# A change to a kernel

A Trainium2 kernel in raw Bass for eight cores. Each change is traced through the code before it is run; then its result is given, and at the end why.

## The inputs

From the reference program:

~~~python
D_MODEL = 1024
BATCH = 1
SEQ = 1024
DEPTH = 1
CHUNK = 64
RMS_EPS = 1e-6
LN_EPS = 1e-5
D_FF = 2816
DN_HEADS = 8
DN_DK = 128
DN_DV = 128
DN_CONV = 4
DN_QK = DN_HEADS * DN_DK
DN_V = DN_HEADS * DN_DV
GM_GROUPS = 8
GM_WIDTH = 1024
GM_CH = GM_WIDTH // GM_GROUPS
GM_CHUNK = 128
D_IN = 2 * DN_QK + 2 * DN_V + 2 * DN_HEADS + 2 * GM_WIDTH + 2 * D_MODEL
kernel_name = "hybrid_deltanet_gmlp_macaron"
_drawn_inputs = setup_inputs
def setup_inputs(seed: int = 0) -> dict:
    key = jax.random.key(seed)
    ks = iter(jax.random.split(key, 32))
    f32 = jnp.float32
    def dense(shape, fan_in):
        return jax.random.normal(next(ks), shape, f32) * (fan_in ** -0.5)
    def gain(shape):
        return 1.0 + 0.05 * jax.random.normal(next(ks), shape, f32)
    L = DEPTH
    x = jax.random.normal(next(ks), (BATCH, SEQ, D_MODEL), f32)
    ffn1_norm_w = gain((L, D_MODEL))
    ffn1_w_gate = dense((L, D_MODEL, D_FF), D_MODEL)
    ffn1_w_up = dense((L, D_MODEL, D_FF), D_MODEL)
    ffn1_w_down = dense((L, D_FF, D_MODEL), D_FF)
    mix_norm_w = gain((L, D_MODEL))
    w_in = dense((L, D_MODEL, D_IN), D_MODEL)
    dn_conv_w = dense((L, DN_CONV, 2 * DN_QK + DN_V), DN_CONV)
    dn_a_log = jnp.log(jax.random.uniform(next(ks), (L, DN_HEADS), f32, 1.0, 16.0))
    dt = jnp.exp(jax.random.uniform(next(ks), (L, DN_HEADS), f32, np.log(1e-3), np.log(1e-1)))
    dn_dt_bias = dt + jnp.log(-jnp.expm1(-dt))
    dn_out_norm_w = gain((L, DN_DV))
    dn_w_o = dense((L, DN_V, D_MODEL), DN_V)
    sgu_norm_w = gain((L, GM_WIDTH))
    sgu_norm_b = 0.02 * jax.random.normal(next(ks), (L, GM_WIDTH), f32)
    sgu_w_s = 0.5 * dense((L, GM_GROUPS, GM_CHUNK, GM_CHUNK), GM_CHUNK)
    sgu_b = gain((L, GM_GROUPS, GM_CHUNK))
    gmlp_w_o = dense((L, GM_WIDTH, D_MODEL), GM_WIDTH)
    w_out = dense((L, D_MODEL, D_MODEL), D_MODEL)
    ffn2_norm_w = gain((L, D_MODEL))
    ffn2_w_gate = dense((L, D_MODEL, D_FF), D_MODEL)
    ffn2_w_up = dense((L, D_MODEL, D_FF), D_MODEL)
    ffn2_w_down = dense((L, D_FF, D_MODEL), D_FF)
    final_norm_w = gain((D_MODEL,))
    return {"x": x, "ffn1_norm_w": ffn1_norm_w, "ffn1_w_gate": ffn1_w_gate, "ffn1_w_up": ffn1_w_up,
            "ffn1_w_down": ffn1_w_down, "mix_norm_w": mix_norm_w, "w_in": w_in, "dn_conv_w": dn_conv_w,
            "dn_a_log": dn_a_log, "dn_dt_bias": dn_dt_bias, "dn_out_norm_w": dn_out_norm_w,
            "dn_w_o": dn_w_o, "sgu_norm_w": sgu_norm_w, "sgu_norm_b": sgu_norm_b, "sgu_w_s": sgu_w_s,
            "sgu_b": sgu_b, "gmlp_w_o": gmlp_w_o, "w_out": w_out, "ffn2_norm_w": ffn2_norm_w,
            "ffn2_w_gate": ffn2_w_gate, "ffn2_w_up": ffn2_w_up, "ffn2_w_down": ffn2_w_down,
            "final_norm_w": final_norm_w}
def setup_inputs(seed=0):
    import zlib
    import numpy as np
    out = dict(_drawn_inputs(seed))
    spreads = {}
    factors = {'dn_out_norm_w': 3.534,
     'sgu_norm_w': 8.0,
     'sgu_norm_b': 32.94,
     'sgu_b': 3.664,
     'ffn2_norm_w': 3.222}
    for name, (base, spread) in spreads.items():
        noise = np.random.default_rng([zlib.crc32(name.encode()), seed]).standard_normal(out[name].shape)
        drawn = base * np.exp(spread * noise) if base else spread * noise
        out[name] = __import__('jax').numpy.asarray(drawn.astype(out[name].dtype))
    for name, factor in factors.items():
        out[name] = (out[name] * factor).astype(out[name].dtype)
    return out
~~~

## The kernel

This version passes the check below. Parts that the changes do not touch are left out, as marked.

~~~python
import concourse.bass as bass
import numpy as np
from concourse import mybir
from contextlib import ExitStack
P = 128
CORES = 8
SEQ = 1024
OWN = SEQ // CORES
HALVES = 2
HALF = SEQ // HALVES
D = 1024
DT = D // P
# ... lines 13 to 15 left out
HEADS = 8
TAPS = 4
C = 128
NCH = HALF // C
HG = 4
AB = 64
LANE_A = 32
B32 = 32
BLK = 512
NB = D // BLK
# ... lines 26 to 29 left out
LATE = 3
# ... lines 31 to 34 left out
V_N1, V_NM, V_N2, V_DT, V_AL, V_SBIAS, V_CW = 0, 8, 16, 24, 25, 26, 34
# ... lines 36 to 45 left out
        self.units, self.kts, self.at = [], [], {}
# ... lines 47 to 51 left out
        self.at[kind, p, i, g] = x
# ... lines 53 to 67 left out
        for kind, after in (("abT", 1), ("cum", 2)) + ((("xs", 1), ("xd", 3)) if p == 0 else ()):
# ... lines 69 to 96 left out
def spread_over(pieces, chunks, stages, chunk_weights):
# ... lines 98 to 100 left out
    scale = sum(map(cost, pieces)) / sum(weights)
# ... lines 102 to 109 left out
def build(nc, x, vec, cst, w_gate1, w_up1, w_down1, w_q, w_k, w_v, w_ba, w_mix, w_yb, w_ya, w_out, w_gu2, w_dn2,
# ... lines 111 to 120 left out
    with ctx:
        KB = 1024
        here = [(nc.sbuf_base + 63) // 64 * 64]
        def region(size):
            at = here[0]
            here[0] += (size + 31) // 32 * 32
            return at
        def tile(name, shape, dt, at):
            return nc.alloc_sbuf_tensor_at(name, shape, dt, offset=at)
        def new(name, shape, dt=f32):
            return tile(name, shape, dt, region(int(np.prod(shape[1:])) * 4))
        XH_AT, XL_AT, HH_AT, HL_AT, H_AT, K_AT, V_AT = (region(16 * KB) for _ in range(7))
        half = [P, DT, HALF]
        xh, xl = tile("xh", half, f32r, XH_AT), tile("xl", half, f32r, XL_AT)
        hh, hl = tile("hh", half, f32r, HH_AT), tile("hl", half, f32r, HL_AT)
        h = tile("h", half, f32, H_AT)
        kf, vf = tile("kf", half, f32, K_AT), tile("vf", half, f32, V_AT)
# ... lines 138 to 146 stand in the diff
        e_at = [DN_AT + 4 * KB]
        def tail_tile(name, dt):
            e_at[0] += 4 * KB
            assert e_at[0] <= DN_AT + DN_SIZE
            return tile(name, [P, DT * P], dt, e_at[0] - 4 * KB)
# ... lines 152 to 163 left out
            b = raw_of[n][0]
            seen[b] = seen.get(b, 0) + 1
            raw_fills.append(seen[b])
        GATE_AT = here[0]
# ... lines 168 to 174 stand in the diff
        st, bnst, consts, a_rate = new("st", [P, 16]), new("bnst", [P, 16]), new("consts", [P, 8]), new("a_rate", [P, 8])
        assert here[0] <= nc.sbuf_usable_end, (here[0], nc.sbuf_usable_end)
        def over(name, key, shape):
            return tile(name, shape, f32, DN_AT + dn_offset[key])
        dn_offset, o_ = {}, 0
        for key, t in dn.items():
            dn_offset[key] = o_
            o_ += int(np.prod(t.shape[1:])) * 4
        ab_z, ab_y, ab_t = (over(n, (k, 0), [P, HALF]) for n, k in (("ab_z", "X"), ("ab_y", "D"), ("ab_t", "AT")))
# ... lines 184 to 186 left out
        qf = tile("qf", [P, HEADS, OWN], f32, HH_AT)
        gv, gu, go = (tile(n, own, f32, HH_AT + 4 * KB * (j + 1)) for j, n in enumerate(("gv", "gu", "go")))
# ... lines 189 to 203 left out
        aux = [ctx.enter_context(nc.psum_tensor(f"aux{s}", [P, HALF], f32)) for s in range(4)]
        bank = {(g, n): aux[2 * g + n][:, :].rearrange("p (h i) -> p h i", h=HG) for g in range(2) for n in range(2)}
        bankc = {(g, n): aux[2 * g + n][:, 0:HG * B32].rearrange("p (h i) -> p h i", h=HG) for g in range(2) for n in range(2)}
        bank64 = {(g, n): aux[2 * g + n][:, 0:HG * 2 * B32].rearrange("p (h i) -> p h i", h=HG)
                  for g in range(2) for n in range(2)}
        bankt = {g: aux[2 * g][:, HALF // 2:HALF // 2 + HG * B32].rearrange("p (h i) -> p h i", h=HG) for g in range(2)}
        quad = [slice(B32 * b, B32 * b + B32) for b in range(P // B32)]
        def sem(name):
            return ctx.enter_context(nc.semaphore(name))
        w_loaded = [sem(f"w_loaded{s}") for s in range(RAW_RING_E)]
# ... lines 214 to 220 stand in the diff
        cv = {n: sem(f"conv_{n}") for n in ("in", "step", "done", "silu")}
# ... lines 222 to 229 stand in the diff
        tl = {n: sem(f"tail_{n}") for n in (
            "o_sq", "o_var", "o_root", "o_inv", "o_n", "on", "oT", "oh", "ol", "ya", "m", "mT", "mh", "ml", "h2", "n2_sq",
            "n2_var", "n2_root", "n2_inv", "h2T", "x2h", "x2l", "silu", "hid", "hidT", "hh", "hl", "h3", "nf_sq", "nf_var",
            "nf_sum", "nf_root", "nf_inv", "out")}
# ... lines 234 to 268 left out
        L2_Q = 2 * HEADS
        def dv(c, g):
            return 2 * c + g + 1
        def bc_mid(t, n):
            return t.unsqueeze(1).to_broadcast([P, n, t.shape[-1]])
        def bc_row(t, w):
            return t.unsqueeze(2).to_broadcast([P, t.shape[-1], w])
# ... lines 276 to 281 stand in the diff
            return slice((c % NCH) * C, (c % NCH) * C + C)
        LAST = 2 * NCH - 1
        lane = slice(LANE_A, LANE_A + HEADS)
        def l2_batch(p, b):
            return [(p * HEADS + hd, hd) for hd in range(HG * b, HG * b + HG)]
# ... lines 287 to 327 left out
        def _(sp):
            sp.dma_start(vecs[:, :], vec).then_inc(vec_in, 16)
# ... lines 330 to 387 left out
        def _(act):
            A = nc.scalar.activation
            done = [0]
            def splits(through):
                while done[0] <= min(through, len(plan.kts) - 1):
# ... lines 393 to 397 left out
                    A(his[b][:, 0:w], raws[r][:, 0:w], ACT.Copy).then_inc(w_hi_done, 1)
# ... lines 399 to 401 left out
            def square(i, k):
                if k:
                    act.wait_ge(nm["added"], DT * i + k)
                A(sq[:, :], h[:, k, :], ACT.Square).then_inc(nm["sq"], 1)
            def root(i, source, ready=None):
                act.wait_ge(*(ready or (nm["sums"], (i + 1) // 2 + 1)))
                A(col[i][:, 0:NCH], source[:, 0:NCH], ACT.Sqrt, bias=consts[:, 0:1], scale=1.0 / D).then_inc(nm["root"], 1)
            def broadcast(i, source, ready=None):
                act.wait_ge(*(ready or (nm["bc"], (i + 1) // 2 + 1)))
                A(rstd[i % 2][:, :], source[:, :], ACT.Copy).then_inc(nm["rstd"], 1)
            def ffn_piece(u):
# ... lines 413 to 416 left out
                elif u.kind == "up":
                    act.wait_ge(ff["prod"], ffi(u) + 1)
                    A(hh[:, u.i - sum(FF_GROUPS[:u.g]), :], up_s[:, :], ACT.Copy).then_inc(ff["hi"], 1)
                elif u.g == len(FF_GROUPS) - 1:
                    i = 2 * u.p + 1
                    act.wait_ge(ff["down"], dni(u) + 1)
                    A(xh[:, u.i, :], h[:, u.i, :], ACT.Copy, scale=vecs[:, V_NM + u.i:V_NM + u.i + 1]).then_inc(nm["hi"], 1)
                    square(i, u.i)
            def l2_inverse(batch):
                for e, j in batch:
                    act.wait_ge(l2["sum"], e + 1)
                    A(aux[j % HG][:, :], aux[j % HG][:, :], ACT.Ln, bias=consts[:, 2:3]).then_inc(l2["ln"], 1)
                for e, j in batch:
                    act.wait_ge(l2["ln"], e + 1)
                    A(aux[j % HG][:, :], aux[j % HG][:, :], ACT.Exp, scale=-0.5).then_inc(l2["inv"], 1)
            def l2_square(e, t, w):
                act.wait_ge(cv["silu"], conv_index[w] + 1)
                if e >= 2:
                    act.wait_ge(l2["sum"], e - 1)
                A((gate_s, up_s)[e % 2][:, :], t, ACT.Square).then_inc(l2["sq"], 1)
# ... lines 437 to 449 stand in the diff
                    a = acc[u.u % NACC]
                    if at == ("k", 1):
                        root(2 * p + 1, aux[0])
                    if u.kind == "ab":
                        broadcast(2 * p + 1, aux[0])
# ... lines 455 to 458 left out
                    if u.kind == "cum":
                        act.wait_ge(ab["gv"], 2 * p + 2)
                        A(eg[:, :], a[:, 0:NCH * HEADS], ACT.Exp).then_inc(ab["gact"], 1)
                        A(gl[:, :], a[:, NCH * HEADS:2 * NCH * HEADS], ACT.Exp).then_inc(ab["gact"], 1)
                        A(kd[:, :], kd[:, :], ACT.Exp).then_inc(ab["gact"], 1)
# ... lines 464 to 468 left out
                    if p == 0 and at == ("v", HEADS - 1):
                        act.wait_ge(acc_done, u.u + 1)
                        for k in range(DT):
                            act.wait_ge(x_in[1][k // (DT // 2)], 16)
                            A(xh[:, k, :], h[:, k, :], ACT.Copy, scale=vecs[:, V_N1 + k:V_N1 + k + 1]).then_inc(nm["hi"], 1)
# ... lines 474 to 483 left out
                    if at == ("k", 3):
                        beta_decay(p)
                    if at == ("k", 5):
                        l2_inverse(l2_batch(p, 0))
# ... lines 488 to 502 stand in the diff
                            last = A(dn["Xc", g][quad[b], :, :], bankc[g, 1][quad[b], :, :], ACT.Copy)
                        last.then_inc(ds["X5"], 1)
                    elif s == "u5":
                        act.wait_ge(ds["T"], (c * 5 + 4) * 2 + g + 1)
                        for b, q in enumerate(quad):
                            A(dn["TT", g][q, :, q], dn["TTc", g][q, :, :], ACT.Copy)
                        for b in range(2):
                            A(dn["Tf", g][quad[b], :, quad[b]], dn["Tc", g][quad[b], :, :], ACT.Copy)
                        act.wait_ge(ds["u5"], dv(c, g))
                        A(dn["TT", g][quad[0], :, quad[1]], bankc[g, 0][quad[0], :, :], ACT.Copy, scale=-1.0)
# ... lines 513 to 520 stand in the diff
                        A(dn["X6", g][64:128, :, :], bank64[g, 1][64:128, :, :], ACT.Copy).then_inc(ds["X6"], 1)
# ... lines 522 to 527 stand in the diff
                    if s < len(u.slots) - 1:
                        return
                rc = col[3][:, NCH - 1:NCH]
                o = slice(BLK * u.i, BLK * u.i + BLK)
                if u.kind in PROJ:
                    act.wait_ge(acc_done, u.u + 1)
                    dst = {"gv": gv, "gu": gu, "go": go, "ga": ga, "gb": gb}[u.kind]
                    f = {"gv": ACT.Gelu, "gu": ACT.Gelu, "go": ACT.Silu}.get(u.kind, ACT.Sigmoid)
                    A(dst[:, o], acc[u.u % NACC][:, :], f, scale=rc).then_inc(pr["act"], 1)
# ... lines 537 to 539 left out
                elif u.kind == "q" and u.i % HG == HG - 1:
# ... lines 541 to 545 left out
                    A((up_s, total)[b][:, :], t, ACT.Square).then_inc(l2["sq"], 1)
                elif u.kind == "qs" and u.i == NB - 1:
                    for b in range(NB):
                        t = acc[U["qs", 0, b, 0].u % NACC]
                        act.wait_ge(acc_done, U["qs", 0, b, 0].u + 1)
                        A(t[:, :], t[:, :], ACT.Ln, bias=consts[:, 2:3]).then_inc(l2["ln"], 1)
                    for b in range(NB):
                        t = acc[U["qs", 0, b, 0].u % NACC]
                        act.wait_ge(l2["ln"], L2_Q + b + 1)
                        A(t[:, :], t[:, :], ACT.Exp, scale=-0.5, bias=consts[:, 3:4]).then_inc(l2["inv"], 1)
                elif u.kind == "hT":
                    act.wait_ge(acc_done, u.u + 1)
                    A(ht[:, o], acc[u.u % NACC][:, :], ACT.Copy).then_inc(pr["hT"], 1)
# ... lines 559 to 562 left out
                if u.kind == "gu" and u.i == 0:
                    act.wait_ge(pr["var"], 1)
                    A(st[:, 2:3], st[:, 1:2], ACT.Sqrt, bias=consts[:, 1:2]).then_inc(pr["root"], 1)
            act.wait_ge(setup, 6)
            act.wait_ge(vec_in, 16)
            for k in range(DT):
                act.wait_ge(x_in[0][k], 16)
                A(xh[:, k, :], h[:, k, :], ACT.Copy, scale=vecs[:, V_N1 + k:V_N1 + k + 1]).then_inc(nm["hi"], 1)
# ... lines 571 to 595 left out
            for g in range(2):
                act.wait_ge(tl["o_var"], g + 1)
                A(st[:, 4 + HG * g:4 + HG * g + HG], st[:, 4 + HG * g:4 + HG * g + HG], ACT.Sqrt, bias=consts[:, 0:1],
                  scale=1.0 / P).then_inc(tl["o_root"], 1)
# ... lines 600 to 607 left out
            def tail_piece(u, s):
# ... lines 609 to 615 left out
                if (u, s) in h2_flips:
                    g = h2_flips[u, s]
                    act.wait_ge(tl["h2T"], g + 1)
                    for k in range(HG * g, HG * g + HG):
                        A(x2h[:, k, :], bank[g, 0][:, k % HG, :], ACT.Copy,
                          scale=vecs[:, V_N2 + k:V_N2 + k + 1]).then_inc(tl["x2h"], 1)
# ... lines 622 to 648 left out
        def _(dve):
            TT, TS, STT = nc.vector.tensor_tensor, nc.vector.tensor_scalar, nc.vector.scalar_tensor_tensor
            mult, add, sub = ALU.mult, ALU.add, ALU.subtract
# ... lines 652 to 663 left out
            def low(i, k, vcol):
                dve.wait_ge(nm["hi"], DT * i + k + 1)
                STT(xl[:, k, :], h[:, k, :], vecs[:, vcol + k:vcol + k + 1], xh[:, k, :].bitcast(f32), mult, sub)\
                    .then_inc(nm["ready"], 1)
# ... lines 668 to 688 left out
            def ffn_piece(u):
# ... lines 690 to 706 left out
                else:
# ... lines 708 to 711 left out
                    STT(h[:, u.i, :], a[:, :], 0.5, h[:, u.i, :], mult, add).then_inc(ff["down"], 1)
# ... lines 713 to 722 left out
            def conv(u):
# ... lines 724 to 726 left out
                dst = {"k": kf, "v": vf, "q": qf}[u.kind][:, u.i, :]
# ... lines 728 to 730 left out
                if u.p == 0 and conv_index[u]:
                    dve.wait_ge(pad, 2 + conv_index[u])
                src = conv_late if u in late else conv_in
                if u.kind == "q":
                    TT(src[:, 0:n + TAPS - 1], a[:, first:], rstd[1][:, first:], mult).then_inc(cv["in"], 1)
                else:
                    if u.p:
                        nc.vector.tensor_copy(src[:, 0:TAPS - 1], halo[:, row - HEADS, 0:TAPS - 1]).then_inc(pad, 1)
                    TT(src[:, TAPS - 1:TAPS - 1 + n], a[:, :], rstd[1][:, :], mult).then_inc(cv["in"], 1)
                    if u.p:
                        dve.wait_ge(pad, 2 + 2 * HEADS + row - HEADS + 1)
                dve.wait_ge(cv["in"], conv_index[u] + 1)
                tap = V_CW + row * TAPS
                step(TS(dst, src[:, TAPS - 1:TAPS - 1 + n], vecs[:, tap + TAPS - 1:tap + TAPS], None, mult))
                for j in range(TAPS - 2, -1, -1):
                    ins = STT(dst, src[:, j:j + n], vecs[:, tap + j:tap + j + 1], dst, mult, add)
                    if j:
                        step(ins)
                ins.then_inc(cv["done"], 1)
                if u.p == 0:
                    nc.vector.tensor_copy(halo[:, row - HEADS, 0:TAPS - 1], conv_in[:, n:n + TAPS - 1]).then_inc(pad, 1)
            def l2_scale(batch, t):
# ... lines 753 to 761 stand in the diff
                    nc.vector.memset(la[:, :], 0.0).then_inc(pad, 1)
                    dve.wait_ge(pad, 2)
                for u in kv[p]:
                    at = u.kind, u.i
                    a = acc[u.u % NACC]
                    if at == ("k", 1):
                        inverse(2 * p + 1)
                    if u.kind == "xs":
                        inverse(2)
# ... lines 771 to 791 stand in the diff
                            TT(ab_z[0:AB, :], acc[w.u % NACC][0:AB, :], rstd[1][0:AB, :], mult).then_inc(ab["z"], 1)
                        elif w in conv_index:
                            conv(w)
                    if u.slots:
# ... lines 796 to 806 stand in the diff
                    if at == ("v", 6 if p == 0 else HEADS - LATE - 1):
                        l2_scale(l2_batch(p, 1), lambda j: kf[:, j, :])
            def block_mask(n, part=slice(0, P)):
                return blocks[part, n, :].unsqueeze(1).to_broadcast([part.stop - part.start, HG, B32])
            def flat(t):
# ... lines 812 to 827 stand in the diff
                        dve.wait_ge(cv["done"], conv_index[U["v", c // NCH, last_v, 0]] + 1)
                        if c == 0:
                            dve.wait_ge(pad, 2 + 2 * HEADS)
                    for g, B in both:
                        dve.wait_ge(ds["tk"], dv(c, g))
                        TT(B("Ktm"), bank[g, 0], cols(kd, g, c), mult).then_inc(ds["Kd"], 1)
                elif s == "kk":
# ... lines 835 to 853 stand in the diff
                            last = TT(dn["TTc", g][q, :, :], dn["NT", g][q, :, q], block_mask(1, q), mult)
                        last.then_inc(ds["L0"], 1)
                    for g, B in both:
                        dve.wait_ge(ds["L0"], dv(c, g))
                        TT(B("TTc"), block_mask(0), B("TTc"), sub).then_inc(ds["TT"], 1)
                    for g, B in both:
                        dve.wait_ge(ds["TT"], c * 10 + g + 1)
                        nc.vector.transpose(flat(dn["Tc", g]), flat(dn["TTc", g])).then_inc(ds["T"], 1)
                elif s == "KS":
# ... lines 863 to 868 stand in the diff
                        dve.wait_ge(ds["V"], dv(c, g))
                        TT(B("V"), B("V"), B("X"), sub).then_inc(ds["Rr"], 1)
                elif s[:2] == "xp":
                    l = int(s[2])
                    for g, B in both:
                        dve.wait_ge(ds["xp"], (c * 4 + l - 1) * 2 + g + 1)
                        TT(B("Xc"), bankc[g, 1], block_mask(1 + l), mult).then_inc(ds["X"], 1)
                elif s[:2] == "up":
                    l = int(s[2])
                    for g, B in both:
                        dve.wait_ge(ds["up"], (c * 4 + l - 1) * 2 + g + 1)
                        dve.wait_ge(ds["T"], (c * 5 + l - 1) * 2 + g + 1)
                        TT(B("TTc"), B("TTc"), bankc[g, 0], sub).then_inc(ds["TT"], 1)
# ... lines 882 to 901 stand in the diff
                if s is not None:
                    ahead(u.slots[s])
                    if s < len(u.slots) - 1:
                        return
                o = slice(BLK * u.i, BLK * u.i + BLK)
                a = acc[u.u % NACC]
                a_h = a[:, :].rearrange("p (h i) -> p h i", h=HG)
                if u.kind == "qs" and u.i == NB - 1:
                    for b in range(NB):
                        t = qf[:, heads(b), :].rearrange("p h i -> p (h i)")
                        dve.wait_ge(l2["inv"], L2_Q + b + 1)
                        TT(t, t, acc[U["qs", 0, b, 0].u % NACC][:, :], mult).then_inc(l2["used"], 1)
                if u.kind == "gu" and u.i == 0:
                    for b in range(NB):
                        dve.wait_ge(pr["act"], b + 1)
                        nc.vector.bn_stats(bnst[:, 6 * b:6 * b + 6], gv[:, BLK * b:BLK * b + BLK]).then_inc(pr["bn"], 1)
                    dve.wait_ge(pr["bn"], NB)
                    nc.vector.bn_aggr(st[:, 0:2], bnst[:, 0:12]).then_inc(pr["var"], 1)
                if u.kind == "gu" and u.i == 1:
# ... lines 921 to 924 left out
                    TS(z[:, :], gv[:, :], st[:, 0:1], st[:, 3:4], sub, mult).then_inc(pr["z"], 1)
                    dve.wait_ge(pr["z"], 1)
                    dve.wait_ge(rows_in, 48)
                    TT(z[:, :], z[:, :], sw[:, :], mult).then_inc(pr["zw"], 1)
                    dve.wait_ge(pr["zw"], 1)
                    TT(z[:, :], z[:, :], sb[:, :], add).then_inc(pr["zs"], 1)
                    nc.vector.memset(w_st[:, :].rearrange("p (m t) -> p m t", m=HEADS)[GM_CHUNK_BLOCK:P, :, 0:GM_CHUNK_BLOCK],
                                     0.0).then_inc(pr["w_st"], 1)
                if u.kind == "go":
                    dve.wait_ge(pr["act"], PROJ.index("go") * NB + u.i + 1)
                    t = go[:, o].rearrange("p (h i) -> p h i", h=HG)
                    TT(t, t, bc_mid(dn_w[:, :], HG), mult).then_inc(pr["gd"], 1)
                if u.kind == "mix":
                    dve.wait_ge(acc_done, u.u + 1)
                    t = z[:, o].rearrange("p (h i) -> p h i", h=HG)
                    TT(t, a_h, bc_row(vecs[:, V_SBIAS + HG * u.i:V_SBIAS + HG * u.i + HG], P), add).then_inc(pr["mix_read"], 1)
                    dve.wait_ge(pr["mix_read"], u.i + 1)
                    dve.wait_ge(pr["act"], PROJ.index("gu") * NB + u.i + 1)
                    TT(z[:, o], z[:, o], gu[:, o], mult).then_inc(pr["sg"], 1)
                if u.kind == "sgT":
                    dve.wait_ge(pr["sgh"], u.i + 1)
                    TT(sgl[:, heads(u.i), :], a_h, sgh[:, heads(u.i), :].bitcast(f32), sub).then_inc(pr["sgl"], 1)
                if u.kind == "yb":
                    dve.wait_ge(acc_done, u.u + 1)
                    dve.wait_ge(pr["act"], PROJ.index("gb") * NB + u.i + 1)
                    TT(gb[:, o], a[:, :], gb[:, o], mult).then_inc(pr["yb"], 1)
            zero_total(0)
            dve.wait_ge(vec_in, 16)
            for k in range(DT):
                low(0, k, V_N1)
                if k == 0:
                    splits(1)
                add_square(0, k)
            dve.wait_ge(cst_in, 80)
            for u in ffn[0]:
                if u.u == 0:
# ... lines 961 to 966 stand in the diff
                for s in STAGES:
                    stage(c, s)
                    for u, _s in fill[c, s]:
                        ffn_piece(u)
            hidden_low()
            kv_pieces(1)
            for c in range(NCH, 2 * NCH):
# ... lines 974 to 988 left out
            for g in range(2):
# ... lines 990 to 992 left out
                TT(t.rearrange("p (h i) -> p h i", h=HG), bank[g, 1], bc_row(inv, P), mult).then_inc(tl["o_n"], 1)
            for g in range(2):
                t = on[:, BLK * g:BLK * g + BLK]
                dve.wait_ge(tl["o_n"], g + 1)
                dve.wait_ge(pr["gd"], NB)
                TT(t, t, go[:, BLK * g:BLK * g + BLK], mult).then_inc(tl["on"], 1)
            for u, part in kept[2:]:
                mid_piece(u, part)
            for g in range(2):
                dve.wait_ge(tl["oh"], g + 1)
                TT(ol[:, heads(g), :], bank[g, 0], oh[:, heads(g), :].bitcast(f32), sub).then_inc(tl["ol"], 1)
# ... lines 1004 to 1064 left out
        def _(pe):
            MM = nc.tensor.matmul
# ... lines 1067 to 1106 left out
            def sums(i, t, unit_done=None):
                pe.wait_ge(nm["added"], DT * i + DT)
# ... lines 1109 to 1123 left out
            def l2_sum(e, j):
                pe.wait_ge(l2["sq"], e + 1)
                MM(aux[j % HG][:, :], ones[:, :], (gate_s, up_s)[e % 2][:, :], start=True, stop=True).then_inc(l2["sum"], 1)
            def kv_pieces(p):
                if p:
                    pe.wait_ge(ds["S"], 2 * NCH)
                for u in kv[p]:
                    at = u.kind, u.i
# ... lines 1132 to 1136 left out
                    if at == ("k", 0):
                        sums(2 * p + 1, aux[0])
                    if at == ("k", 1):
                        spread(2 * p + 1, aux[0])
                    if u.kind == "k" and 2 <= u.i < 2 + HG:
                        if u.i == 2:
# ... lines 1143 to 1149 stand in the diff
                        last.then_inc(acc_done, 1)
                    if u.kind == "cum":
                        pe.wait_ge(ab["cols"], 2 * p + 2)
                        for j, t in enumerate((upper, ones)):
                            o = j * NCH * HEADS
                            last = MM(a[:, o:o + NCH * HEADS], t[:, :], la[:, :], start=True, stop=True)
                        last.then_inc(acc_done, 1)
                    if at in (("v", 1), ("v", 3 - p)):
                        for j in (0, 1) if u.i == 1 else (2, 3):
                            pe.wait_ge(l2["used"], p * HEADS + j + 1)
                            l2_sum(*l2_batch(p, 1)[j])
                    if u.kind == "xs":
                        sums(2, a, acc_done)
                    if u.kind == "xd":
                        spread(2, a, acc_done)
            def stage(c, s):
                t = own_chunk(c)
                k_ = lambda g, hd: kf[:, HG * g + hd, t]
# ... lines 1168 to 1181 stand in the diff
                        for hd in range(HG):
# ... lines 1183 to 1189 stand in the diff
                        if c == LAST:
                            pe.wait_ge(l2["used"], L2_Q + NB)
                            pe.wait_ge(ds["Kd"], dv(c, g))
                            for hd in range(HG):
                                last = MM(bank[g, 0][:, hd, :], k_(g, hd), qf[:, HG * g + hd, :], start=True, stop=True)
                            last.then_inc(ds["qk"], 1)
                    elif s == "KS":
                        if c == LAST:
                            pe.wait_ge(ds["AT"], g + 1)
                        pe.wait_ge(ds["Kd"], dv(c, g))
# ... lines 1200 to 1208 stand in the diff
                                last = MM(bankc[g, 1][q, hd, :], B("NT")[q, hd, q], B("Tc")[q, hd, :], start=True, stop=True)
                        last.then_inc(ds["xp"], 1)
                    elif s[:2] == "up":
                        l = int(s[2])
                        pe.wait_ge(ds["X"], (c * 4 + l - 1) * 2 + g + 1)
                        if l == 1:
                            pe.wait_ge(ds["eKS"], dv(c, g))
# ... lines 1216 to 1219 left out
                        last.then_inc(ds["up"], 1)
                    elif s == "x5":
                        pe.wait_ge(ds["T"], (c * 5 + 4) * 2 + g + 1)
# ... lines 1223 to 1227 left out
                        last.then_inc(ds["x5"], 1)
                    elif s == "u5":
                        pe.wait_ge(ds["X5"], dv(c, g))
# ... lines 1231 to 1237 left out
                        last.then_inc(ds["u5"], 1)
                        for hd in range(HG):
                            last = nc.tensor.transpose(bank[g, 1][:, hd, :], vf[:, HG * g + hd, t], ident[:, :])
                        last.then_inc(ds["tv"], 1)
                    elif s == "x6":
                        pe.wait_ge(ds["T5"], dv(c, g))
                        pe.wait_ge(ds["V"], dv(c, g))
# ... lines 1245 to 1248 left out
                        last.then_inc(ds["x6"], 1)
                    elif s == "u6":
                        pe.wait_ge(ds["X6"], dv(c, g))
# ... lines 1252 to 1255 left out
                        last.then_inc(ds["u6"], 1)
                    elif s == "TR":
                        pe.wait_ge(ds["Rr"], dv(c, g))
                        pe.wait_ge(ds["T6"], dv(c, g))
                        for hd in range(HG):
                            last = MM(bank[g, 0][:, hd, :], B("TT")[:, hd, :], B("V")[:, hd, :], start=True, stop=True)
                        last.then_inc(ds["TR"], 1)
                    elif s == "Kv":
                        pe.wait_ge(ds["vn"], dv(c, g))
                        if c < LAST:
                            for hd in range(HG):
# ... lines 1267 to 1276 stand in the diff
                a4 = acc[u.u % NACC][:, :].rearrange("p (h i) -> p h i", h=HG)
                if u.kind == "v":
                    features(u, xh, xl)
                elif u.kind in PROJ:
                    positions(u, s, lambda k: xh[:, k, own_at], lambda k: xl[:, k, own_at])
                elif u.kind == "q":
                    features(u, xh, xl)
                elif u.kind == "qs":
                    bank_free(u)
                    pe.wait_ge(l2["sq"], L2_Q + u.i + 1)
                    MM(acc[u.u % NACC][:, :], ones[:, :], (up_s, total)[u.i][:, :], start=True, stop=True).then_inc(acc_done, 1)
# ... lines 1288 to 1313 left out
            def hidden_flip(b):
# ... lines 1315 to 1317 left out
                else:
                    pe.wait_ge(tl["x2l"], DT)
# ... lines 1320 to 1368 left out
def _masks():
    i = np.arange(P)
    later = (i[None, :] >= i[:, None]).astype(np.float32)
    bound = np.where(later > 0, 0.0, -1e30).astype(np.float32)
# ... lines 1373 to 1375 left out
    up = (r >> 1 == c >> 1) & (r & 1 == 0) & (c & 1 == 1)
# ... lines 1377 to 1393 left out
    for at, name in ((V_N1, "ffn1_norm_w"), (V_NM, "mix_norm_w"), (V_N2, "ffn2_norm_w")):
# ... lines 1395 to 1433 left out
~~~

## The check

Each version is built for the chip and then run in the instruction-level simulator with its race detector on. The run must end, and the outputs must be finite and agree with the reference within bounds. A version can fail by a data race, a semaphore race, a deadlock, NaN or inf, wrong values, a read of memory that it has not written, or a refusal by the build. The simulator fills memory that was never written with NaN and refuses most reads of bytes that still belong to an earlier tile.

## Change 1, to the kernel above

~~~diff
--- before.py
+++ after.py
@@ -138,9 +138,10 @@
         DN_AT = here[0]
         dn = {(n, g): new(f"dn_{n}{g}", [P, HG, w]) for n, w in (
             ("S", P), ("TT", P), ("Tf", 2 * B32), ("X", P), ("D", P), ("AT", P), ("Ktm", P), ("V", P), ("NT", P),
-            ("LU", P), ("TTc", B32), ("Tc", B32), ("Xc", B32), ("X6", 2 * B32)) for g in range(2)}
+            ("TTc", B32), ("Tc", B32), ("Xc", B32), ("X6", 2 * B32)) for g in range(2)}
         DN_SIZE = here[0] - DN_AT
         bound, blocks = new("bound", [P, P]), new("blocks", [P, 6, B32])
+        bound_r, ident_r = new("bound_r", [P, P], f32r), new("ident_r", [P, P], f32r)
         raws = [new(f"w_raw{s}", [P, DT * P]) for s in range(RAW_RING)]
         his = [new(f"w_hi{s}", [P, DT * P], f32r) for s in range(SPLIT_RING)]
         los = [new(f"w_lo{s}", [P, DT * P], f32r) for s in range(SPLIT_RING)]
@@ -168,7 +169,7 @@
         gate_s, up_s, total = (new(n, [P, HALF]) for n in ("gate_s", "up_s", "total"))
         rstd = [new(f"rstd{n}", [P, HALF]) for n in range(2)]
         vecs, ident, upper, ones = new("vecs", [P, V_ALL]), new("ident", [P, P]), new("upper", [P, P]), new("ones", [P, P])
-        beta, la, gcol, eg, kd, gl = (new(n, [P, NCH * HEADS]) for n in ("beta", "la", "gcol", "eg", "kd", "gl"))
+        lnb, la, ngb, eg, kd, gl = (new(n, [P, NCH * HEADS]) for n in ("lnb", "la", "ngb", "eg", "kd", "gl"))
         dn_w = new("dn_w", [P, P])
         halo = new("halo", [P, 2 * HEADS, 4])
         col = [new(f"col{n}", [P, 8]) for n in range(6)]
@@ -214,7 +215,7 @@
         w_hi_done, w_ready, w_ready_pool, w_used, acc_done = sem("w_hi_done"), sem("w_ready"), sem("w_ready_pool"), sem("w_used"), sem("acc_done")
         x_in = [[sem(f"x_in{p}_{k}") for k in range((DT, 2)[p])] for p in range(HALVES)]
         vec_in, cst_in, rows_in, fw_in = sem("vec_in"), sem("cst_in"), sem("rows_in"), sem("fw_in")
-        setup, delta_zero, pad = sem("setup"), sem("delta_zero"), sem("pad")
+        setup, delta_zero, pad, masks_r = sem("setup"), sem("delta_zero"), sem("pad"), sem("masks_r")
         carrier, out_sem = sem("carrier"), sem("out_sem")
         nm = {n: sem(f"norm_{n}") for n in ("hi", "ready", "sq", "zero", "added", "sums", "root", "inv", "diag", "bc", "rstd")}
         ff = {n: sem(f"ffn_{n}") for n in ("gate", "silu", "up", "prod", "hi", "ready", "down")}
@@ -222,8 +223,8 @@
         l2 = {n: sem(f"l2_{n}") for n in ("sq", "sum", "ln", "inv", "used")}
         ab = {n: sem(f"ab_{n}") for n in ("z", "act", "dve", "t", "cols", "g", "gv", "gact")}
         ds = {n: sem(f"dn_{n}") for n in (
-            "LU", "G", "argA", "arg", "D", "tk", "Kd", "kk", "NTa", "NT", "L0", "TT", "T", "EG", "qk", "AT", "qd", "tv", "V",
-            "KS", "eKS", "Rr", "xp", "X", "up", "x5", "X5", "u5", "T5", "x6", "X6", "u6", "T6", "TR", "vn", "o", "Kv", "Sg",
+            "G", "D", "tk", "Kd", "kk", "NT", "L0", "TT", "T", "qk", "AT", "qS", "qd", "tv", "V",
+            "KS", "eKS", "Rr", "xp", "X", "up", "x5", "X5", "u5", "T5", "x6", "X6", "u6", "T6", "TR", "vn", "o", "Kv",
             "S")}
         pr = {n: sem(f"proj_{n}") for n in ("act", "hT", "bn", "var", "root", "inv", "z", "zw", "zs", "w_st", "gd", "mix",
                                             "mix_read", "sg", "sgT", "sgh", "sgl", "yb")}
@@ -276,6 +277,9 @@
         def cols(t, g, c):
             o = (c % NCH) * HEADS + HG * g
             return bc_row(t[:, o:o + HG], P)
+        def head_col(t, g, c, hd):
+            o = (c % NCH) * HEADS + HG * g + hd
+            return t[:, o:o + 1]
         def heads(g):
             return slice(HG * g, HG * g + HG)
         def own_chunk(c):
@@ -437,13 +441,12 @@
             def beta_decay(p):
                 act.wait_ge(ab["z"], p + 1)
                 A(ab_y[0:AB, :], ab_z[0:AB, :], ACT.Copy).then_inc(ab["act"], 1)
-                A(ab_t[lane, :], ab_z[lane, :], ACT.Abs, bias=vecs[lane, V_DT:V_DT + 1]).then_inc(ab["act"], 1)
+                A(ab_t[0:AB, :], ab_z[0:AB, :], ACT.Abs, bias=vecs[0:AB, V_DT:V_DT + 1]).then_inc(ab["act"], 1)
                 A(a_rate[lane, 0:1], vecs[lane, V_AL:V_AL + 1], ACT.Exp).then_inc(ab["act"], 1)
-                act.wait_ge(ab["act"], 6 * p + 3)
-                A(ab_t[lane, :], ab_t[lane, :], ACT.Exp, scale=-1.0).then_inc(ab["act"], 1)
-                act.wait_ge(ab["act"], 6 * p + 4)
-                A(ab_t[lane, :], ab_t[lane, :], ACT.Ln, bias=consts[lane, 4:5]).then_inc(ab["act"], 1)
-                A(ab_y[0:HEADS, :], ab_y[0:HEADS, :], ACT.Sigmoid).then_inc(ab["act"], 1)
+                act.wait_ge(ab["act"], 5 * p + 2)
+                A(ab_t[0:AB, :], ab_t[0:AB, :], ACT.Exp, scale=-1.0).then_inc(ab["act"], 1)
+                act.wait_ge(ab["act"], 5 * p + 4)
+                A(ab_t[0:AB, :], ab_t[0:AB, :], ACT.Ln, bias=consts[0:AB, 4:5]).then_inc(ab["act"], 1)
             def kv_pieces(p):
                 for u in kv[p]:
                     at = u.kind, u.i
@@ -488,15 +491,15 @@
                     if at == ("v", 4 - 2 * p):
                         l2_inverse(l2_batch(p, 1))
             def stage(c, s):
-                if s == "G" and c == LAST:
-                    for g in range(2):
-                        act.wait_ge(ds["G"], dv(c, g))
-                        A(dn["V", g][:, :, :], bank[g, 1], ACT.Exp).then_inc(ds["EG"], 1)
                 for g in range(2):
                     B = lambda n: dn[n, g][:, :, :]
                     if s == "G":
-                        act.wait_ge(ds["arg"], dv(c, g))
-                        A(B("D"), B("X"), ACT.Exp).then_inc(ds["D"], 1)
+                        act.wait_ge(ds["G"], dv(c, g))
+                        if c:
+                            act.wait_ge(ds["NT"], dv(c - 1, g))
+                        for hd in range(HG):
+                            last = A(dn["D", g][:, hd, :], bank[g, 1][:, hd, :], ACT.Exp, bias=head_col(ngb, g, c, hd))
+                        last.then_inc(ds["D"], 1)
                     elif s == "x5":
                         act.wait_ge(ds["x5"], dv(c, g))
                         for b in (1, 3):
@@ -513,8 +516,6 @@
                         A(dn["TT", g][quad[2], :, quad[3]], bankc[g, 0][quad[2], :, :], ACT.Copy, scale=-1.0)
                         A(dn["Tf", g][quad[1], :, quad[0]], bankt[g][quad[1], :, :], ACT.Copy, scale=-1.0).then_inc(ds["T5"], 1)
                         act.wait_ge(ds["tv"], dv(c, g))
-                        if c == LAST:
-                            act.wait_ge(ds["qd"], g + 1)
                         A(B("V"), bank[g, 1], ACT.Copy).then_inc(ds["V"], 1)
                     elif s == "x6":
                         act.wait_ge(ds["x6"], dv(c, g))
@@ -522,6 +523,10 @@
                     elif s == "u6":
                         act.wait_ge(ds["u6"], dv(c, g))
                         A(dn["TT", g][0:64, :, 64:128], bank64[g, 0][0:64, :, :], ACT.Copy, scale=-1.0).then_inc(ds["T6"], 1)
+                    elif s == "TR":
+                        act.wait_ge(ds["TR"], dv(c, g))
+                        act.wait_ge(ds["Rr"], dv(c, g))
+                        A(B("X"), bank[g, 0], ACT.Copy).then_inc(ds["vn"], 1)
             def mid_piece(u, s):
                 if s is not None:
                     ahead(u.slots[s])
@@ -753,9 +758,6 @@
                 for e, j in batch:
                     dve.wait_ge(l2["inv"], e + 1)
                     TT(t(j), t(j), aux[j % HG][:, :], mult).then_inc(l2["used"], 1)
-            def log_decay(c):
-                for g in range(2):
-                    TT(dn["LU", g][:, :, :], bc_mid(upper[:, :], HG), cols(la, g, c), mult).then_inc(ds["LU"], 1)
             def kv_pieces(p):
                 if p == 0:
                     nc.vector.memset(conv_in[:, 0:TAPS - 1], 0.0).then_inc(pad, 1)
@@ -771,21 +773,20 @@
                     if u.kind == "abT":
                         dve.wait_ge(acc_done, u.u + 1)
                         t = a[:, 0:NCH * AB].rearrange("p (c x) -> p c x", c=NCH)
-                        for dst, lanes in ((beta, slice(0, HEADS)), (la, lane)):
+                        for dst, lanes in ((lnb, slice(0, HEADS)), (la, lane)):
                             nc.vector.tensor_copy(dst[:, :].rearrange("p (c h) -> p c h", c=NCH), t[:, :, lanes])\
                                 .then_inc(ab["cols"], 1)
                     if u.kind == "cum":
                         dve.wait_ge(acc_done, u.u + 1)
-                        nc.vector.tensor_copy(gcol[:, :], a[:, 0:NCH * HEADS]).then_inc(ab["gv"], 1)
+                        dve.wait_ge(ab["cols"], 2 * p + 2)
+                        TT(ngb[:, :], lnb[:, :], a[:, 0:NCH * HEADS], sub).then_inc(ab["gv"], 1)
                         dve.wait_ge(ab["gv"], 2 * p + 1)
-                        TT(kd[:, :], a[:, NCH * HEADS:2 * NCH * HEADS], gcol[:, :], sub).then_inc(ab["gv"], 1)
+                        TT(kd[:, :], a[:, NCH * HEADS:2 * NCH * HEADS], ngb[:, :], add).then_inc(ab["gv"], 1)
                     if u.kind == "ab":
                         dve.wait_ge(nm["rstd"], 2 * p + 1 + 1)
-                    if at == ("v", HEADS - 1 - p * LATE):
-                        log_decay(NCH * p)
-                        if p == 0:
-                            for k in range(DT):
-                                low(2, k, V_N1)
+                    if at == ("v", HEADS - 1) and p == 0:
+                        for k in range(DT):
+                            low(2, k, V_N1)
                     for w in evacuated(p, u):
                         if w.kind == "ab":
                             dve.wait_ge(acc_done, w.u + 1)
@@ -796,11 +797,14 @@
                         ahead(u.slots[0])
                     if at == ("k", 5):
                         dve.wait_ge(ab["z"], p + 1)
-                        dve.wait_ge(ab["act"], 6 * p + 6)
+                        dve.wait_ge(ab["act"], 5 * p + 5)
                         TS(ab_y[lane, :], ab_z[lane, :], vecs[lane, V_DT:V_DT + 1], 0.0, add, ALU.max).then_inc(ab["dve"], 1)
-                        dve.wait_ge(ab["dve"], 3 * p + 1)
+                        TS(ab_y[0:HEADS, :], ab_z[0:HEADS, :], 0.0, None, ALU.min).then_inc(ab["dve"], 1)
+                        dve.wait_ge(ab["dve"], 5 * p + 1)
                         TT(ab_y[lane, :], ab_y[lane, :], ab_t[lane, :], add).then_inc(ab["dve"], 1)
-                        dve.wait_ge(ab["dve"], 3 * p + 2)
+                        dve.wait_ge(ab["dve"], 5 * p + 2)
+                        TT(ab_y[0:HEADS, :], ab_y[0:HEADS, :], ab_t[0:HEADS, :], sub).then_inc(ab["dve"], 1)
+                        dve.wait_ge(ab["dve"], 5 * p + 3)
                         TS(ab_y[lane, :], ab_y[lane, :], a_rate[lane, 0:1], -1.0, mult, mult).then_inc(ab["dve"], 1)
                     if at == ("k", 7):
                         l2_scale(l2_batch(p, 0), lambda j: kf[:, j, :])
@@ -812,16 +816,7 @@
                 return t[:, :, :].rearrange("p h i -> p (h i)")
             def stage(c, s):
                 both = [(g, lambda n, g=g: dn[n, g][:, :, :]) for g in range(2)]
-                if s == "G":
-                    for g, B in both:
-                        dve.wait_ge(ds["G"], dv(c, g))
-                        if c == LAST:
-                            dve.wait_ge(ds["EG"], g + 1)
-                        TT(B("X"), bank[g, 1], cols(gcol, g, c), sub).then_inc(ds["argA"], 1)
-                    for g, B in both:
-                        dve.wait_ge(ds["argA"], dv(c, g))
-                        TT(B("X"), B("X"), bc_mid(bound[:, :], HG), ALU.min).then_inc(ds["arg"], 1)
-                elif s == "tk":
+                if s == "tk":
                     if c % NCH == 0:
                         dve.wait_ge(ab["gact"], 3 * (c // NCH) + 3)
                         last_v = HEADS - 1 - (LATE if c else 0)
@@ -835,19 +830,11 @@
                     for g, B in both:
                         dve.wait_ge(ds["D"], dv(c, g))
                         dve.wait_ge(ds["kk"], dv(c, g))
-                        TT(B("NT"), bank[g, 1], B("D"), mult).then_inc(ds["NTa"], 1)
-                    for g, B in both:
-                        dve.wait_ge(ds["NTa"], dv(c, g))
-                        TT(B("NT"), B("NT"), cols(beta, g, c), mult).then_inc(ds["NT"], 1)
+                        TT(B("NT"), bank[g, 1], B("D"), mult).then_inc(ds["NT"], 1)
                     if c == LAST:
                         for g, B in both:
                             dve.wait_ge(ds["qk"], g + 1)
                             TT(B("AT"), bank[g, 0], B("D"), mult).then_inc(ds["AT"], 1)
-                        for g, B in both:
-                            dve.wait_ge(ds["AT"], g + 1)
-                            dve.wait_ge(ds["EG"], g + 1)
-                            dve.wait_ge(l2["used"], L2_Q + NB)
-                            TT(B("D"), qf[:, heads(g), :], B("V"), mult).then_inc(ds["qd"], 1)
                     for g, B in both:
                         dve.wait_ge(ds["NT"], dv(c, g))
                         for q in quad:
@@ -863,6 +850,11 @@
                     for g, B in both:
                         dve.wait_ge(ds["KS"], dv(c, g))
                         TT(B("X"), bank[g, 0], cols(eg, g, c), mult).then_inc(ds["eKS"], 1)
+                    if c == LAST:
+                        for g, B in both:
+                            dve.wait_ge(ds["qS"], g + 1)
+                            dve.wait_ge(ds["AT"], g + 1)
+                            TT(B("D"), bank[g, 1], cols(eg, g, c), mult).then_inc(ds["qd"], 1)
                 elif s == "x6":
                     for g, B in both:
                         dve.wait_ge(ds["eKS"], dv(c, g))
@@ -882,20 +874,13 @@
                     for g, B in both:
                         dve.wait_ge(ds["TT"], (c * 5 + l) * 2 + g + 1)
                         nc.vector.transpose(flat(dn["Tc", g]), flat(dn["TTc", g])).then_inc(ds["T"], 1)
-                elif s == "x5" and (c + 1) % NCH:
-                    log_decay(c + 1)
-                elif s == "TR":
-                    for g, B in both:
-                        dve.wait_ge(ds["TR"], dv(c, g))
-                        TT(B("X"), bank[g, 0], cols(beta, g, c), mult).then_inc(ds["vn"], 1)
                 elif s == "Kv" and c < LAST:
                     for g, B in both:
-                        dve.wait_ge(ds["KS"], dv(c, g))
-                        TT(B("S"), B("S"), cols(gl, g, c), mult).then_inc(ds["Sg"], 1)
-                    for g, B in both:
-                        dve.wait_ge(ds["Sg"], dv(c, g))
                         dve.wait_ge(ds["Kv"], dv(c, g))
-                        TT(B("S"), B("S"), bank[g, 0], add).then_inc(ds["S"], 1)
+                        for hd in range(HG):
+                            state = dn["S", g][:, hd, :]
+                            last = STT(state, state, head_col(gl, g, c, hd), bank[g, 0][:, hd, :], mult, add)
+                        last.then_inc(ds["S"], 1)
             def mid_piece(u, s):
                 if u in late:
                     conv(u)
@@ -961,6 +946,8 @@
                     inverse(0)
                 ffn_piece(u)
             hidden_low()
+            nc.vector.tensor_copy(bound_r[:, :], bound[:, :]).then_inc(masks_r, 1)
+            nc.vector.tensor_copy(ident_r[:, :], ident[:, :]).then_inc(masks_r, 1)
             kv_pieces(0)
             dve.wait_ge(delta_zero, 6)
             for c in range(NCH):
@@ -1143,7 +1130,7 @@
                             pe.wait_ge(nm["rstd"], 2 * p + 1 + 1)
                         l2_sum(*l2_batch(p, 0)[u.i - 2])
                     if u.kind == "abT":
-                        pe.wait_ge(ab["dve"], 3 * p + 3)
+                        pe.wait_ge(ab["dve"], 5 * p + 5)
                         for c in range(NCH):
                             last = nc.tensor.transpose(a[:, AB * c:AB * c + AB], ab_y[0:AB, c * P:c * P + P],
                                                        ident[0:AB, 0:AB])
@@ -1168,14 +1155,17 @@
                 if s == "G" and c % NCH == 0:
                     pe.wait_ge(l2["used"], HEADS * (c // NCH + 1))
                     pe.wait_ge(delta_zero, 6)
+                    pe.wait_ge(masks_r, 2)
                 if s == "u5" and c % NCH == 0:
                     pe.wait_ge(cv["silu"], conv_index[U["v", c // NCH, HEADS - 1, 0]] + 1)
                 for g in range(2):
                     B = lambda n: dn[n, g]
                     if s == "G":
-                        pe.wait_ge(ds["LU"], dv(c, g))
-                        MM(aux[2 * g + 1][:, :], ones[:, :], B("LU")[:, :, :].rearrange("p h i -> p (h i)"),
-                           start=True, stop=True).then_inc(ds["G"], 1)
+                        MM(bank[g, 1], ident_r[:, :], bc_mid(bound_r[:, :], HG), start=True, stop=False)
+                        for hd in range(HG):
+                            last = MM(bank[g, 1][:, hd, :], head_col(la, g, c, hd).to_broadcast([P, P]), upper[:, :],
+                                      start=False, stop=hd == HG - 1)
+                        last.then_inc(ds["G"], 1)
                     elif s == "tk":
                         if c:
                             pe.wait_ge(ds["S"], dv(c - 1, g))
@@ -1183,7 +1173,7 @@
                             last = nc.tensor.transpose(bank[g, 0][:, hd, :], k_(g, hd), ident[:, :])
                         last.then_inc(ds["tk"], 1)
                     elif s == "kk":
-                        pe.wait_ge(ds["argA"], dv(c, g))
+                        pe.wait_ge(ds["D"], dv(c, g))
                         for hd in range(HG):
                             last = MM(bank[g, 1][:, hd, :], k_(g, hd), k_(g, hd), start=True, stop=True)
                         last.then_inc(ds["kk"], 1)
@@ -1200,9 +1190,16 @@
                         for hd in range(HG):
                             last = MM(bank[g, 0][:, hd, :], k_(g, hd), B("S")[:, hd, :], start=True, stop=True)
                         last.then_inc(ds["KS"], 1)
+                        if c == LAST:
+                            pe.wait_ge(ds["NT"], dv(c, g))
+                            for hd in range(HG):
+                                last = MM(bank[g, 1][:, hd, :], qf[:, HG * g + hd, :], B("S")[:, hd, :], start=True, stop=True)
+                            last.then_inc(ds["qS"], 1)
                     elif s[:2] == "xp":
                         l = int(s[2])
                         pe.wait_ge(ds["T"], (c * 5 + l - 1) * 2 + g + 1)
+                        if c == LAST and l == 1:
+                            pe.wait_ge(ds["qd"], g + 1)
                         carry()
                         for hd in range(HG):
                             for q in quad:
@@ -1267,10 +1264,10 @@
                                 last = MM(bank[g, 0][:, hd, :], B("Ktm")[:, hd, :], B("X")[:, hd, :], start=True, stop=True)
                             last.then_inc(ds["Kv"], 1)
                         else:
-                            pe.wait_ge(ds["qd"], g + 1)
+                            MM(bank[g, 1], ident[:, :], B("D")[:, :, :], start=True, stop=False)
                             for hd in range(HG):
-                                MM(bank[g, 1][:, hd, :], B("D")[:, hd, :], B("S")[:, hd, :], start=True, stop=False)
-                                last = MM(bank[g, 1][:, hd, :], B("AT")[:, hd, :], B("X")[:, hd, :], start=False, stop=True)
+                                last = MM(bank[g, 1][:, hd, :], B("AT")[:, hd, :], B("X")[:, hd, :], start=False,
+                                          stop=hd == HG - 1)
                             last.then_inc(ds["o"], 1)
             own_at = slice(OWN0, HALF)
             def mid_piece(u, s):
~~~

### Trace

1. The hunks in order.
- The tile dict drops `LU` (2 KiB × 2). `bound_r` and `ident_r` (512 B each, f32r) are added.
- `beta`, `gcol` become `lnb`, `ngb`. Semaphore `masks_r` is added. In `ds`, LU, argA, arg, NTa, EG and Sg go, and qS comes. `head_col` gives one column.
- ACT `beta_decay`: Abs/Exp/Ln over rows 0:64, Sigmoid gone, 5 increments per half.
- ACT stages: G does Exp from `bank[g,1]` with bias `ngb`. The u5 wait on `qd` goes. TR copies `bank[g,0]` to X.
- DVE: `log_decay` gone, cum makes `ngb` and `kd`, `ab["dve"]` counts 5. The G stage is gone, NT is one multiply, and `qd` moves to KS. The TR branch goes, and S updates by STT per head.
- DVE also copies the masks.
- PE: G has a mask matmul plus four cumulative ones, kk waits D, KS adds qS in the last chunk, xp1 waits qd, and the last Kv begins with ident × D.

2. Space. DN was 2·(9·2+1+1.5+1)=43 KiB and is now 39 KiB; the masks add 1 KiB, a net loss of 3 KiB. Does `assert e_at[0] <= DN_AT + DN_SIZE` still hold? From offset 4 KiB, eight 4 KiB tiles fit (36 ≤ 39), where nine fitted before (40 ≤ 43). The number of tail tiles stands in lines left out, so this stays unsettled. Only TTc, Tc, Xc and X6 shift. Tail tile 8 (32..36 KiB) now covers NT, TTc and Tc instead of NT and LU, and those were last used by the up/x5 stages, before Kv.

3. Algebra. G gives out[i,j] = sum over k of la[k]·upper[k,j] = g_j, plus bound[i,j]. With bias lnβ_i − g_i, D = β_i·exp(g_j − g_i), or exp(−1e30)=0 for j<i. The NT multiply by β is folded in. AT = qk·D carries β_i and X no longer does, so AT·X is unchanged. `kd` = total + ngb = total − g + lnβ, so Ktm·X also matches. The minimum with 0 only clamped rounding, since g falls.

4. ln β. `ab_y[0:8]` = min(z,0) − ln(1+exp(−|z|)) is log sigmoid. `bias=vecs[0:AB, V_DT:V_DT+1]` now reaches rows 0:8, which must hold 0 in that column. The filling of that column stands in lines left out. The printed lines show only lane use of it, and no fault follows from them.

5. Counts for p=0 and p=1. ACT: Copy 1, Abs 2, a_rate 3; wait 5p+2 covers Abs. Exp 4; wait 5p+4; Ln 5. ACT is strict FIFO, so the third increment cannot stand in for the second. DVE waits 5p+5. DVE: lane TS 1, head TS 2; wait 5p+1; lane TT 3; wait 5p+2; head TT 4; wait 5p+3; lane TS 5. PE waits 5 or 10. Each wait names its producer. Two-input ops use the same quadrant, 0 with 0 and 32 with 32.

6. cum. `ab["cols"]` 2p+2 covers lnb. `ngb` takes one PSUM input, then `kd` waits 2p+1, and ACT waits 2p+2 before its Exps. For p=1, can ngb be overwritten while ACT still reads it for c=3? DVE waited `ds["D"]` at kk of c=3, so no. For gl, PE waits `ds["S"]`, 8 before kv_pieces(1), and its acc_done leads through gv to the ACT write.

7. PE at G. Operands: `la` was written before `ab["cols"]`, which PE waited at cum; `upper` served in cum; the masks have `masks_r` 2, produced after DVE's `cst_in` 80. Does dropping the LU wait free `bank[g,1]` too early? At c=0 and 4, `l2["used"]` 8 and 16 remain. At c=1, the last reader is ACT's X6 copy, and PE waited X6 at u6. The names put G first in each chunk, but `STAGES` itself is left out.

8. Accumulation at G. The Trainium skill on PSUM says a starting matmul clears bits over the whole bank on the quadrants it writes, and later ones add where bits are set. The first writes all 512 columns on all partitions, and the four head slices use start=False, so each adds to the mask. A stationary [P,1] column broadcast to [P,P] is a step-0 free dimension with dim 0 still partitions; the skill states no ban on it. −1e30 times 0 gives zero, not NaN.

9. ACT at G waits ds G, and NT(c−1) before rewriting D. NT is D's only reader for c<7. At c=0, D0 is also ab_y: PE's abT transposes read it, and acc_done, DVE's cols, cum and gv precede ACT's G. At c=4 the same holds. PE's kk waits D before overwriting `bank[g,1]`, and no other engine reads it then.

10. TR. ACT waits TR and Rr, so DVE's read of X at x6 is over before ACT writes it. PE Kv waits vn, which covers both X and the read of `bank[g,0]`. For c=3, DVE waits Kv before ab_z reuses X0. At u5, V was read by PE's TR of c−1, and ACT waited that TR.

11. State update. STT reads S, a gl column and one PSUM bank, which is legal. The removed KS wait is covered by Kv, since matmuls finish in program order. The increment sits on the last of four on a FIFO queue. The next tk waits S before reusing `bank[g,0]`.

12. Last chunk, c=7. PE KS waits AT and Kd, writes `bank[g,0]`, waits NT(7,g) (16 at most), then writes q·S to `bank[g,1]`; kk's reader is finished. S(6) was waited at tk, and qf by `L2_Q + NB` at kk. DVE does eKS for both g, then waits qS and AT before overwriting D. The NT read of D was waited by DVE at the L0 part. PE xp1 waits qd before reusing `bank[g,1]`. No cycle appears: DVE's qS needs Kd, NT and AT, issued earlier.

13. Final Kv. ident × D [128,4,128] starts over the full 512 columns, and the AT·X matmuls add. D's writer was awaited through qd at xp1, and the bank's last reader through X6. eg·(qᵀS) equals the old (q·exp(g))ᵀS.

14. Weighing. No race, count error or wrong factor is found in printed lines. The riskiest new access is q·S in `bank[g,1]`, closed by `pe.wait_ge(ds["NT"], dv(c, g))` and by the `qd` wait at xp1. What remains is the unseen tail tile count against the smaller DN and the V_DT rows. The forecast is a pass.

Verdict before the run: it passes the check (chance of passing: 77 in 100).

### Result

The version passed the check. It also gave the right result on a Trainium2 chip.

## Why change 1 passed

A near version failed with a data race:

~~~text
PsumBankConflict: PSUM bank conflict (core 0): PE WRITE(aux1) and the earlier Activation WRITE(aux1) both use PSUM bank 5, partitions 0-31, and nothing orders them: the earlier instruction is Activation instruction #558 and engine PE is only synchronized with Activation instructions through #551.
Prior Instruction I-2257 : ACT Activation wait:S[l2_ln]>=14 out=[dt.float32@aux1_set:[[512, 128], [1, 512]]] in=[dt.float32@aux1_set:[[512, 128], [1, 512]], 0, -0.5, 0] func=ActivationFunctionType.Exp  update:S[l2_inv]++1
[cut]
~~~

From that version to this one:

~~~diff
--- before.py
+++ after.py
@@ -1153,9 +1153,8 @@
                 t = own_chunk(c)
                 k_ = lambda g, hd: kf[:, HG * g + hd, t]
-                if s == "G" and c == 0:
+                if s == "G" and c % NCH == 0:
+                    pe.wait_ge(l2["used"], HEADS * (c // NCH + 1))
+                    pe.wait_ge(delta_zero, 6)
                     pe.wait_ge(masks_r, 2)
-                    pe.wait_ge(delta_zero, 6)
-                if s == "tk" and c % NCH == 0:
-                    pe.wait_ge(l2["used"], HEADS * (c // NCH + 1))
                 if s == "u5" and c % NCH == 0:
                     pe.wait_ge(cv["silu"], conv_index[U["v", c // NCH, HEADS - 1, 0]] + 1)
~~~

The place that could most easily have broken is the first write of stage G into `bank[g, 1]`. For g=0 that bank is `aux[1]`, which the l2 normalisation also uses. G no longer waits for `ds["LU"]`; what holds it back at c=4 is `pe.wait_ge(l2["used"], HEADS * (c // NCH + 1))`, that is 16. DVE adds each count only after waiting for `l2["inv"]` and reading the bank. A count of 16 therefore means all sixteen banks' worth of `Ln` and `Exp` are finished.

The near version moved this wait to `tk` and left G only `masks_r` and `delta_zero`, at c=0 alone. Its message names an ACT `Exp` on aux1 that waits `l2_ln>=14`. That is e=13, half 1, head 5, and 5 % 4 = 1. PE was ordered with ACT only through #551, and the Exp is #558. The PE write is not identified by stage. It is G of chunk 4: in half 1 `sums` and `spread` use `aux[0]`, no later l2 sum returns to aux1, and the repair changes nothing else that could order a PE write to aux1 after this `Exp`.

The deciding rule comes from the message, and the Trainium skill's PSUM page agrees: two engines need an order on one bank and quadrant.

The trace in hindsight. The forecast was right. Step 7 decided it: it kept "`l2["used"]` 8 and 16" in front of G, the very wait whose move broke the near version. Step 14 named another access, q·S, as the riskiest.

Step 2: "last used by the up/x5 stages" is false for NT, which PE still reads at x6, and for TTc and Tc, which ACT still reads at u5; that is also before Kv. Step 2: "Only TTc, Tc, Xc and X6 shift" is false, since every region allocated after DN, such as `bound` and the weight rings, moves too.

The tail tile count (2), the V_DT rows (4) and `STAGES` (7) rested on left-out lines. The pass settles that the tail tiles fit, and the results show no harm from the V_DT rows or the stage order.

To carry over. When a PE stage loses a wait on another engine's input and becomes an earlier writer of a shared PSUM bank, list the bank's previous users at the first chunk of each half. Check that a wait on the last of them stands before that write, not at a later stage.
